# A change to a kernel

A Trainium2 kernel in raw Bass. Each change is traced through the code before it is run; then its result is given, and at the end why.

## The inputs

From the reference program:

~~~python
D_MODEL = 1024
BATCH = 1
SEQ = 512
DEPTH = 2
CHUNK = 64
Q_BLOCK = 128
N_A_LAYERS = DEPTH // 2
N_B_LAYERS = DEPTH - N_A_LAYERS
CONV_WIDTH = 31
D_FF = 4 * D_MODEL
N_HEADS = 8
QK_NOPE_DIM = 128
QK_ROPE_DIM = 64
QK_HEAD_DIM = QK_NOPE_DIM + QK_ROPE_DIM
V_HEAD_DIM = 128
Q_LORA_RANK = 384
KV_LORA_RANK = 256
ROPE_BASE = 10000.0
RMS_EPS = 1e-6
LN_EPS = 1e-5
DEPTH_2 = 1
DN_HEADS = 4
DN_HEAD_DIM = 128
DN_WIDTH = DN_HEADS * DN_HEAD_DIM
DN_QKV_WIDTH = 3 * DN_WIDTH
DN_CONV = 4
DN_CHUNK = 64
SWA_HEADS = 8
SWA_KV_HEADS = 2
SWA_HEAD_DIM = 64
SWA_GROUP = SWA_HEADS // SWA_KV_HEADS
SWA_WIDTH = SWA_HEADS * SWA_HEAD_DIM
SWA_KV_WIDTH = SWA_KV_HEADS * SWA_HEAD_DIM
WINDOW = 128
SWA_BLOCK = 128
REL_BUCKETS = 32
REL_MAX_DIST = 128
N_BRANCHES = 2
D_FF_2 = ((8 * D_MODEL // 3 + 255) // 256) * 256
D_IN = DN_QKV_WIDTH + DN_WIDTH + 2 * DN_HEADS + SWA_WIDTH + 2 * SWA_KV_WIDTH + N_BRANCHES * D_MODEL
EPS = 1e-6
_drawn_inputs = setup_inputs
def setup_inputs(seed=0):
    out = dict(first_inputs(seed))
    for name, value in second_inputs(seed + 1).items():
        if name != "x":
            out[name + "_2"] = value
    return out
def setup_inputs(seed=0):
    import zlib
    import numpy as np
    out = dict(_drawn_inputs(seed))
    spreads = {}
    factors = {'conv_b_pw1': 2.763,
     'conv_ln_b': 2.687,
     'mla_q_norm_g': 3.72,
     'attn_norm_2': 8.0,
     'dn_out_norm_2': 8.0,
     'swa_q_norm_2': 8.0,
     'swa_k_norm_2': 8.0,
     'swa_sinks_2': 200.0,
     'rel_bias_2': 23.291,
     'ffn_norm_2': 7.877}
    for name, (base, spread) in spreads.items():
        noise = np.random.default_rng([zlib.crc32(name.encode()), seed]).standard_normal(out[name].shape)
        drawn = base * np.exp(spread * noise) if base else spread * noise
        out[name] = __import__('jax').numpy.asarray(drawn.astype(out[name].dtype))
    for name, factor in factors.items():
        out[name] = (out[name] * factor).astype(out[name].dtype)
    return out
~~~

## The kernel

This version passes the check below. Parts that the changes do not touch are left out, as marked.

~~~python
import math
from contextlib import ExitStack
import concourse.bass as bass
from concourse import mybir
from concourse.alu_op_type import AluOpType as ALU
F32 = mybir.dt.float32
F32R = mybir.dt.float32r
ACT = mybir.ActivationFunctionType
AX_X = mybir.AxisListType.X
P = 128
SEQ = 512
TT = SEQ // P
# ... lines 13 to 18 left out
PE_TAPS, POOL_TAPS = 4, 7
# ... lines 20 to 33 left out
RELW = 3 * P
# ... lines 35 to 60 left out
START, WIDTH = {}, []
for _name, _w in (("pw1", [CW] * 8), ("pw2", [CW] * 4), ("ffn_0", [CW] * 32), ("latent", [CW] * 3),
                  ("uk", [512] * 4), ("uq", [768] * 6), ("uv", [512] * 4), ("wo", [CW] * 4),
# ... lines 64 to 67 left out
    START[_name] = len(WIDTH)
# ... lines 69 to 74 left out
BY_DVE = {c + i for c in LAST for i in range(3)} | {START["latent"] + 2, START["uq"]}
# ... lines 76 to 100 left out
def build(nc, A, out):
    ctx = ExitStack()
    with ctx:
# ... lines 104 to 111 left out
        xh = sb("xh", [P, DT, SEQ], F32R)
# ... lines 113 to 115 left out
        Y = sb("Y", [P, DT, SEQ])
        Z = sb("Z", [P, 16, SEQ])
# ... lines 118 to 151 left out
        rel_scratch = nc.dram_tensor("rel_scratch", (SW_H, P, RELW), F32, kind="Internal")
# ... lines 153 to 205 left out
        hi_ready, lo_ready, chunk_done = sem("hi_ready"), sem("lo_ready"), sem("chunk_done")
# ... lines 207 to 277 left out
        def pre_norms(i):
            first = (("ffn_pre", 0, xh, xl), ("kv_in", 0, xh, xl), ("ffn_pre", DT, xh, xl), ("attn_norm", 0, hh, hl),
                     ("ffn_norm", 0, xh, xl))[i]
# ... lines 281 to 301 left out
        def _(sp):
            def load(c, h=0):
                p, w = c % 2, WIDTH[c]
                if c >= 2:
                    sp.wait_ge(lo_ready, h * 2 + (c - 1))
                src = A["stream"][c, :, 0:w] if isinstance(h, int) else A["stream"][bass.ds(h * 2 + c, 1), :, 0:w]
                dst = wraw[:, p, 0:w]
                if not isinstance(h, int):
                    src = src.rearrange("a p n -> p (a n)")
                sp.dma_start(dst, src).then_inc(raw_loaded[p], 16)
# ... lines 312 to 324 left out
            for c, n in runs(2, N_CHUNK, (START["pw2"] + 2, START["ffn_1"] + 4)
# ... lines 326 to 345 left out
                if c == START["ffn_1"] + 4:
                    sp.wait_ge(rel_stored, 16 * SW_H)
                    sp.wait_ge(resid_half, DT * (MIX1 + 1))
                    for h in range(SW_H):
                        src = bass.AP(rel_scratch, h * P * RELW + P - 1, [[RELW - 1, P], [1, 2 * P]])
                        sp.dma_start(bias[:, h, :], src).then_inc(bias_loaded, 16)
# ... lines 352 to 365 left out
        def _(pool):
            def rest(c, h=0):
# ... lines 368 to 371 left out
                pool.tensor_tensor(wlo[:, p, 0:w], wraw[:, p, 0:w], whi[:, p, 0:w],
                                   ALU.subtract).then_inc(lo_ready, 1)
# ... lines 374 to 380 left out
            pool.wait_ge(lo_ready, 2)
# ... lines 382 to 406 left out
            def out_rest():
# ... lines 408 to 414 left out
                pool.tensor_tensor(wlo[:, p, CW // 2:CW], wraw[:, p, CW // 2:CW], whi[:, p, CW // 2:CW],
                                   ALU.subtract).then_inc(lo_ready, 1)
            for c, n in runs(DT + 2, N_CHUNK, [c + i for c in LAST for i in (0, 3)] +
                             [START["uq"] + 1, START["w_out"], START["w_out"] + 1]):
# ... lines 419 to 433 left out
        def _(act):
# ... lines 435 to 448 left out
            def square(stage, src, j=0):
# ... lines 450 to 452 left out
                act.activation(SQ[:, at % 2, :], src, ACT.Square).then_inc(squares_ready, 1)
# ... lines 454 to 460 left out
            def stats(stage, src, ready, n_feat, eps):
                for j in range(SQUARES[stage]):
                    ready(j)
                    square(stage, src(j), j)
                root(stage, n_feat, eps)
            def split_heads(name, dst, n=8, j0=0):
                for j in range(j0, j0 + n):
                    act.wait_ge(root_read, READS0[name] + j + 1)
                    act.activation(dst(j), NT[:, (SPLIT0[name] + j) % 2, :], ACT.Copy).then_inc(split_hi, 1)
            def root_table():
                act.preload_act_table_set("natural_log_exp_and_others")
            def boundary(i):
# ... lines 473 to 485 left out
                def high(s, j, half):
                    (name, at, hi, _), hi_sem, _, _ = pre_norms(i)[s]
                    act.wait_ge(resid_half, DT * i + DT // 2 * half + j // 2 + 1)
                    act.activation(hi[:, j, TOK[half]], resid[:, j, TOK[half]], ACT.Copy,
# ... lines 490 to 551 left out
            split_heads("mix0_pre", lambda j: xh[:, j, :], 4)
            first_weights(1, 0)
            split_heads("mix0_pre", lambda j: xh[:, j, :], 2, 4)
            first_weights(1, 1).then_inc(hi_ready, 1)
            split_heads("mix0_pre", lambda j: xh[:, j, :], 2, 6)
# ... lines 557 to 572 left out
            def conv_products(j, h=0):
                gated(act, j, h)
                for i in range(POOL_TAPS):
# ... lines 576 to 580 left out
                    src = shifted(PE_TAPS + i, j, h)
                    act.activation(product[i].unsqueeze(1), src.unsqueeze(1) if isinstance(h, int) else src, ACT.Copy,
# ... lines 583 to 598 left out
                    conv_products(j, h)
            for j in range(2):
                tap_weights(j, DT // 2 - 1)
                if j:
                    act.wait_ge(shift_summed, 1)
                    step(act.activation(ps[:, SHIFT, :], ps[:, SHIFT, :], ACT.Copy, scale=1.0 / P))
                    act.activation(RS[:, :], ps[:, SHIFT, :], ACT.Copy).then_inc(shift_ready, 1)
                sigmoid(j, DT // 2 - 1)
                head(c0 + j + DT)
                conv_products(j, DT // 2 - 1)
            root_table()
            for j in range(DT):
                if j < DT - 1:
                    act.wait_ge(tile_shifted, j + 1)
                else:
                    act.wait_ge(conv_ready, DT)
                square("ln", Y[:, j, :], j)
            act.wait_ge(rest_summed, 1)
            act.activation(NT[:, 0, :], ps[:, REST_MEAN, :], ACT.Square, scale=1.0 / D).then_inc(rest_squared, 1)
            act.activation(RS[:, :], ps[:, REST_MEAN, :], ACT.Copy, scale=1.0 / D).then_inc(mean_ready, 1)
            act.wait_ge(var_ready, 1)
            step(act.activation(ps[:, ROOT, :], ps[:, SUMS, :], ACT.Ln, bias=eps_ln))
            act.activation(ps[:, ROOT, :], ps[:, ROOT, :], ACT.Exp, scale=-0.5).then_inc(root_ready, 1)
            base = SPLIT0["ln"]
            for j in range(DT):
                act.wait_ge(root_read, READS0["ln"] + j + 1)
                if j >= 2:
                    act.wait_ge(split_done, base + j - 1)
                step(act.activation(NT[:, (base + j) % 2, :], Y[:, j, :], ACT.Silu,
                                    scale=vec("ln_g", j), bias=vec("ln_b", j)))
                act.activation(hh[:, j, :], NT[:, (base + j) % 2, :], ACT.Copy).then_inc(split_hi, 1)
            root_table()
            c0 = START["pw2"]
            boundary(MIX0)
            def ffn(layer):
                c0 = START[f"ffn_{layer}"]
                def block_of(b, n=8):
                    for j in range(n):
                        c = c0 + j
                        p = c % 2
                        first = isinstance(b, int) and b == 0
                        if j < 4:
                            emptied(act, c, b * 4)
                            if first and j == 1:
                                head(c + 2)
                            if not isinstance(b, int) or 4 * b + j >= 2:
                                act.wait_ge(hidden_ready, b * 4 + (16 * layer + j - 1))
                            t = Z[:, 2 * p:2 * p + 2, :]
                            act.activation(hh[:, 2 * j:2 * j + 2, :], t, ACT.Square)
                            act.activation(Z[:, 4 + 2 * p:6 + 2 * p, :], t, ACT.Square).then_inc(hidden_sq, 1)
                        if not (first and j < 2):
                            head(c + 2, b * 4)
                head(c0 + 2)
                pre_root_of(2 * layer)
                block_of(0)
                with act.Fori(1, FF_BLOCKS - 1) as b:
                    block_of(b)
                block_of(FF_BLOCKS - 1, 4)
                boundary(2 * layer + 1)
            ffn(0)
            def copy_pair(c, dst):
                multiplied(act, c)
                act.activation(dst, ps[:, pair(c):pair(c) + 2, :], ACT.Copy).then_inc(pair_free[c % 2], 1)
            pre_root_of(FFN0)
            c0 = START["latent"]
            emptied(act, c0)
            for j in range(2):
                square("kv", E[:, j, :], j)
            head(c0 + 3)
            root("kv", KV_LORA, eps_rms)
            split_heads("kv", lambda j: xh[:, j, :], 2)
            emptied(act, c0 + 1)
            square("q", E[:, 3, :], 0)
            head(c0 + 4)
            emptied(act, c0 + 2)
            square("q", E[:, 4, :], 1)
            c = START["uk"]
            copy_pair(c, Z[:, 0:2, :])
            head(c + 2)
            square("q", E[:, 5, :], 2)
# ... lines 679 to 688 stand in the diff
                copy_pair(START["uq"] + m, (SQ[:, :, :], rope_raw)[m] if m < 2 else Y[:, 2 * m - 4:2 * m - 2, :])
                head(START["uq"] + m + 2)
            act.wait_ge(roped, 5)
            for m in range(4):
                c = START["uv"] + m
                multiplied(act, c)
                act.activation(V[:, :, m * 256:(m + 1) * 256],
                               ps[:, pair(c):pair(c) + 2, :].rearrange("p b (t n) -> p (b t) n", n=256),
                               ACT.Copy).then_inc(pair_free[c % 2], 1)
                if m < 2:
                    head(c + 2)
            head(START["wo"])
            head(START["wo"] + 1)
            def attend(n_keys, scale, group, dst):
                def back(it):
                    nk = n_keys(it)
                    act.wait_ge(probs_turned, it + 1)
                    if it >= 2:
                        act.wait_ge(pv_done, it - 1)
                    act.activation(SQ[:, it % 2, 0:nk], ps[:, TURN[it % 2], 0:nk], ACT.Copy).then_inc(probs_back, 1)
                def output(g):
                    act.wait_ge(pv_done, group * (g + 1))
                    act.activation(dst(g), ps[:, OUTPUT[g % 2], :], ACT.Copy).then_inc(split_hi, 1)
                for it in range(32):
                    k, s = it % 8, ps[:, SCORE[it % 4], 0:n_keys(it)]
                    act.wait_ge(max_ready, it + 1)
                    act.activation(s, s, ACT.Exp, scale=scale, bias=col("neg_max", k),
                                   accum_out=col("row_sum", k)).then_inc(probs_ready, 1)
                    if it >= 2:
                        back(it - 2)
                    if it - 3 >= group and (it - 3) % group == 0:
                        output((it - 3) // group - 1)
                back(30)
                back(31)
                output(32 // group - 1)
            attend(lambda n: (n % 4 + 1) * P, QKD ** -0.5, 4, lambda g: hh[:, g, :])
            boundary(MIX1)
            ffn(1)
            head(START["sq"] + 1)
            pre_root_of(FFN1)
            emptied(act, START["sk"])
            square("swa_k0", Y[:, 4, :])
            emptied(act, START["sq"])
            square("swa_q0", Y[:, 0, :])
            split_heads("attn2", lambda j: xh[:, j, :], 4)
            head(START["sv_ba"])
            split_heads("attn2", lambda j: xh[:, j, :], 4, 4)
            square("swa_k1", Y[:, 6, :])
            square("swa_q1", Y[:, 1, :])
            root("swa_k0", SW_D, eps_rms)
            root("swa_q0", SW_D, eps_rms)
            head(START["qkv"])
            emptied(act, START["sq"] + 1)
            square("swa_q2", Y[:, 2, :])
            root("swa_k1", SW_D, eps_rms)
            root("swa_q1", SW_D, eps_rms)
            square("swa_q3", Y[:, 3, :])
            c = START["sv_ba"]
            multiplied(act, c)
            act.wait_ge(softplus_in, 1)
            act.activation(sv_tok.rearrange("p (b t n) -> p b t n", t=2, n=P), sv_ba[:, :, :, 0:P],
                           ACT.Copy).then_inc(pair_free[c % 2], 1)
            def beta_and_softplus():
                step(act.activation(cols("beta"), cols("beta"), ACT.Exp, scale=-1.0))
                step(act.activation(cols("beta"), cols("beta"), ACT.Ln, bias=1.0))
                act.activation(cols("beta"), cols("beta"), ACT.Exp, scale=-1.0).then_inc(ba_ready, 1)
                step(act.activation(cols("soft"), cols("dt_in"), ACT.Abs))
                step(act.activation(cols("soft"), cols("soft"), ACT.Exp, scale=-1.0))
                act.activation(soft_sum, cols("soft"), ACT.Ln, bias=1.0)
                act.activation(cols("a_exp"), cols("a_log"), ACT.Exp).then_inc(softplus_out, 1)
            def decays():
                act.wait_ge(decay_summed, 1)
                act.activation(cols("cum"), ps[:, STAT, 0:16], ACT.Copy)
                act.activation(cols("rev_exp"), ps[:, STAT, 16:32], ACT.Exp)
                act.activation(cum_exp, ps[:, STAT, 0:16], ACT.Exp).then_inc(decay_exps, 1)
            def unit_exps(u):
                act.wait_ge(max_ready, UNIT0 + u + 1)
                for h in range(2):
                    act.activation(unit_col("sink_exp", u, h), col("sinks", 2 * (u // 4) + h), ACT.Exp,
                                   bias=unit_col("neg_max", u, h))
                for h in range(2):
# ... lines 770 to 896 left out
                head(c + 2)
            def out_weights():
                c = START["w_out"]
                p = c % 2
                act.wait_ge(raw_loaded[p], 16 * (c // 2 + 1))
                act.activation(whi[:, p, 0:CW // 2], wraw[:, p, 0:CW // 2], ACT.Copy).then_inc(out_hi, 1)
                act.activation(whi[:, p, CW // 2:CW], wraw[:, p, CW // 2:CW], ACT.Copy).then_inc(hi_ready, 1)
            merge_gates(0)
            for i in range(DN_H):
                act.wait_ge(gated_ready, i + 1)
                act.activation(hh[:, 4 + i, :], ps[:, OUT_TURN + i, :], ACT.Copy).then_inc(split_hi, 1)
            merge_gates(1)
            merge_gates(2)
            merge_gates(3)
            for m in range(4):
                c = START["dn"] + m
                multiplied(act, c)
                if m < 2:
                    head(c + 2)
                if m == 2:
                    out_weights()
                act.wait_ge(merged_ready, m + 1)
                act.activation(xh[:, 2 * m:2 * m + 2, :], ps[:, pair(c):pair(c) + 2, :], ACT.Copy).then_inc(merged_hi, 1)
                if m == 3:
                    head(c + 2)
            root_table()
            def out_boundary():
                last = LAST[OUT]
                (name, at, hi, _), hi_sem, _, _ = pre_norms(OUT)[0]
                def added(m, half):
                    if m < 2 or half:
                        emptied(act, last - 3 + m)
                    else:
                        act.wait_ge(resid_half, DT * OUT + m - 1)
                def high(j, half):
                    added(j // 2, half)
                    act.activation(hi[:, j, TOK[half]], resid[:, j, TOK[half]], ACT.Copy,
                                   scale=vec(name, at + j)).then_inc(hi_sem, 1)
                def pre_square(m, tok):
                    act.activation(Z[:, 2 * m:2 * m + 2, tok], resid[:, 2 * m:2 * m + 2, tok],
                                   ACT.Square).then_inc(pre_sq, 1)
                for m in range(2):
                    head(last - 1 + m)
                    added(m, 0)
                    pre_square(m, slice(0, SEQ))
                added(2, 0)
                pre_square(2, TOK[0])
                act.wait_ge(half_done, 2 * OUT + 2)
                for j in range(DT):
                    high(j, 0)
                pre_square(3, TOK[0])
                head(last + 1)
                added(2, 1)
                pre_square(2, TOK[1])
                head(last + 2)
                for j in range(DT):
                    high(j, 1)
                pre_square(3, TOK[1])
            out_boundary()
            pre_root_of(OUT)
            head(START["ffn_2"] + 2)
            for c0, n, k0 in gated_blocks():
                for j in range(n):
                    c = c0 + j
                    gate, value = gate_and_value(c)
                    act.wait_ge(gate_scaled, k0 + j + 1)
                    act.activation(gate, gate, ACT.Silu).then_inc(gate_ready, 1)
                    if c > START["ffn_2"]:
                        head(c + 2)
                    act.wait_ge(hidden_raw, k0 + j + 1)
                    act.activation(in_form(c, hh[:, j, :]), value, ACT.Copy).then_inc(hidden_hi, 1)
                for j in range(n, n + 4):
                    multiplied(act, c0 + j)
                    head(c0 + j + 2)
        @block.vector
        def _(dve):
            steps = [0]
            def step(ins):
                steps[0] += 1
                ins.then_inc(dve_step, 1)
# ... lines 977 to 983 stand in the diff
                base = SPLIT0[name]
                def rest(j):
                    dve.wait_ge(split_hi, base + j + 1)
                    dve.tensor_tensor(lo(j), NT[:, (base + j) % 2, :], hi(j), ALU.subtract).then_inc(split_done, 1)
                for j in range(n):
                    if between and j:
                        between(j)
                    if base + j >= 2:
                        dve.wait_ge(split_done, base + j - 1)
                    dve.scalar_tensor_tensor(out=NT[:, (base + j) % 2, :], in0=src(j), scalar=gain(j),
# ... lines 994 to 999 stand in the diff
                dve.wait_ge(hi_ready, c + 1)
                dve.wait_ge(lo_ready, c)
                multiplied(dve, c - 2)
                dve.tensor_tensor(wlo[:, p, 0:w], wraw[:, p, 0:w], whi[:, p, 0:w], ALU.subtract).then_inc(lo_ready, 1)
            def boundary(i, full, evacuate):
                last = LAST[i]
                def evac(m, half):
                    c = last - 3 + m
                    if half:
                        multiplied(dve, c)
                    else:
                        dve.wait_ge(half_done, 2 * i + m - 1)
                    evacuate(m, half).then_inc(pair_free[c % 2] if half else evac_half, 1)
                def scale(j, half):
                    dve.scalar_tensor_tensor(out=Y[:, j, TOK[half]], in0=Y[:, j, TOK[half]], scalar=post_gain(i)(j),
                                             in1=POST[half], op0=ALU.mult, op1=ALU.mult).then_inc(scaled, 1)
                def add(m, half):
                    dve.wait_ge(scaled, 2 * DT * i + DT * half + 2 * m + 2)
                    r = resid[:, 2 * m:2 * m + 2, TOK[half]]
                    dve.tensor_tensor(r, r, Y[:, 2 * m:2 * m + 2, TOK[half]], ALU.add).then_inc(resid_half, 1)
                def low(s, j, half):
                    (name, at, hi, lo), hi_sem, lo_sem, base = pre_norms(i)[s]
                    dve.wait_ge(hi_sem, base + DT * half + j + 1)
                    dve.scalar_tensor_tensor(out=lo[:, j, TOK[half]], in0=resid[:, j, TOK[half]], scalar=vec(name, at + j),
                                             in1=hi[:, j, TOK[half]], op0=ALU.mult,
                                             op1=ALU.subtract).then_inc(lo_sem, 1)
                for m in range(2):
                    multiplied(dve, last - 3 + m)
                    full(m).then_inc(pair_free[(last - 3 + m) % 2], 1)
                    if m:
                        weights_low(last)
                    dve.wait_ge(post_sq, 8 * i + 2 * m + 2)
                    ins = dve.tensor_tensor(NT[:, m, :], SQ[:, 0, :], SQ[:, 1, :], ALU.add)
                    if m:
                        step(ins)
                        ins = dve.tensor_tensor(presum, NT[:, 0, :], NT[:, 1, :], ALU.add)
                    ins.then_inc(post_added, 1)
                evac(2, 0)
                dve.wait_ge(post_added, 3 * i + 2)
                dve.wait_ge(post_sq, 8 * i + 5)
                for n in range(2):
                    ins = dve.tensor_tensor(presum[:, TOK[0]], presum[:, TOK[0]], sq_half[:, n, :], ALU.add)
                    if n == 0:
                        step(ins)
                ins.then_inc(post_added, 1)
                evac(3, 0)
                dve.wait_ge(post_root, 2 * i + 1)
                scale(0, 0)
                scale(1, 0)
                evac(2, 1)
                scale(2, 0)
                scale(3, 0)
                add(0, 0)
                add(1, 0)
                weights_low(last + 1)
                low(0, 0, 0)
                low(0, 1, 0)
                scale(4, 0)
                scale(5, 0)
                add(2, 0)
                low(0, 2, 0)
                low(0, 3, 0)
                evac(3, 1)
                scale(6, 0)
                scale(7, 0)
                add(3, 0)
                for j in range(4, DT):
                    low(0, j, 0)
                weights_low(last + 2)
                if i == FFN0:
                    for j in range(DT):
                        low(1, j, 0)
                dve.wait_ge(post_root, 2 * i + 2)
                for m in range(2):
                    scale(2 * m, 1)
                    scale(2 * m + 1, 1)
                    add(m, 1)
                for m in range(2):
                    low(0, 2 * m, 1)
                    low(0, 2 * m + 1, 1)
# ... lines 1080 to 1087 left out
                for half in range(2):
                    dve.wait_ge(pre_sq, DT * i + DT // 2 * (half + 1))
                    for n in (4, 2, 1):
# ... lines 1091 to 1094 left out
                        if (n, half, i) == (4, 0, FFN0):
                            weights_low(last + 3)
# ... lines 1097 to 1110 left out
            def between_splits(j):
                if j == 0:
                    first_weights_low(0, slice(0, CW // 2), lambda: dve.wait_ge(first_hi, 1), first_lo)
                if j == 3:
                    first_weights_low(0, slice(CW // 2, CW), lambda: dve.wait_ge(hi_ready, 1), lo_ready)
            norm_split("mix0_pre", lambda j: resid[:, j, :], lambda j: vec("mix_pre", j),
                       lambda j: xh[:, j, :], lambda j: xl[:, j, :], between=between_splits)
            first_weights_low(1, slice(0, CW), lambda: dve.wait_ge(hi_ready, 2), lo_ready)
# ... lines 1119 to 1222 left out
            def out_of(m, half, c):
                return Y[:, 2 * m:2 * m + 2, TOK[half]], half_bank(c, half)
            def mix_boundary(i):
                def full(m):
                    c = LAST[i] - 3 + m
                    if i == MIX0:
                        for n in range(2):
                            ins = dve.tensor_scalar(Y[:, 2 * m + n, :], ps[:, pair(c) + n, :], vec("b_pw2", 2 * m + n),
                                                    None, ALU.add)
                        return ins
                    return dve.tensor_copy(Y[:, 2 * m:2 * m + 2, :], ps[:, pair(c):pair(c) + 2, :])
                def half_of(m, half):
                    c = LAST[i] - 3 + m
                    if i == MIX0:
                        for n in range(2):
                            ins = dve.tensor_scalar(Y[:, 2 * m + n, TOK[half]], half_bank(c, half)[:, n, :],
                                                    vec("b_pw2", 2 * m + n), None, ALU.add)
                        return ins
                    y, x = out_of(m, half, c)
                    return dve.tensor_copy(y, x)
                boundary(i, full, half_of)
            def ffn(layer):
                c0 = START[f"ffn_{layer}"]
                def block_of(b, n=8):
                    for j in range(n):
                        c = c0 + j
                        p = c % 2
                        multiplied(dve, c, b * 4)
                        if j < 4:
                            t = Z[:, 2 * p:2 * p + 2, :]
                            if isinstance(b, int) and b == 0 and j < 2:
                                for half in range(2):
                                    ins = dve.scalar_tensor_tensor(out=t[:, :, TOK[half]], in0=half_bank(c, half),
                                                                   scalar=0.0, in1=rs_pair(TOK[half]), op0=ALU.max,
                                                                   op1=ALU.mult)
                            else:
                                ins = dve.scalar_tensor_tensor(out=t, in0=ps[:, 2 * p:2 * p + 2, :], scalar=0.0,
                                                               in1=rs_pair(), op0=ALU.max, op1=ALU.mult)
                            ins.then_inc(pair_free[p], 1)
                            dve.wait_ge(hidden_sq, b * 4 + (16 * layer + j + 1))
                            dve.tensor_tensor(hl[:, 2 * j:2 * j + 2, :], Z[:, 4 + 2 * p:6 + 2 * p, :],
                                              hh[:, 2 * j:2 * j + 2, :], ALU.subtract).then_inc(hidden_ready, 1)
                        else:
                            y = Y[:, 2 * (j - 4):2 * (j - 4) + 2, :]
                            if isinstance(b, int) and b == 0:
                                ins = dve.tensor_copy(y, ps[:, 2 * p:2 * p + 2, :])
                            else:
                                ins = dve.tensor_tensor(y, y, ps[:, 2 * p:2 * p + 2, :], ALU.add)
                            ins.then_inc(pair_free[p], 1)
                def full(m):
                    c = c0 + 28 + m
                    y, x = Y[:, 2 * m:2 * m + 2, :], ps[:, pair(c):pair(c) + 2, :]
                    return dve.tensor_tensor(y, y, x, ALU.add)
                def half_of(m, half):
                    y, x = out_of(m, half, c0 + 28 + m)
                    return dve.tensor_tensor(y, y, x, ALU.add)
                dve.wait_ge(pre_root, 2 * layer + 1)
                block_of(0)
                with dve.Fori(1, FF_BLOCKS - 1) as b:
                    block_of(b)
                block_of(FF_BLOCKS - 1, 4)
                boundary(2 * layer + 1, full, half_of)
            def normed_halves(c, dst):
                multiplied(dve, c)
                for half in range(2):
                    ins = dve.tensor_tensor(dst[:, :, TOK[half]], half_bank(c, half), rs_pair(TOK[half]), ALU.mult)
                ins.then_inc(pair_free[c % 2], 1)
            def normed_pair(c, dst, bank=None):
                multiplied(dve, c)
                at = pair(c) if bank is None else bank
                dve.tensor_tensor(dst, ps[:, at:at + 2, :], rs_pair(), ALU.mult).then_inc(pair_free[c % 2], 1)
            dve.wait_ge(split_done, SPLIT0["ln"] + DT)
            mix_boundary(MIX0)
            ffn(0)
            dve.wait_ge(pre_root, FFN0 + 1)
            dve.wait_ge(rel_stored, 16 * SW_H)
            normed_halves(START["latent"], E[:, 0:2, :])
            normed_halves(START["latent"] + 1, E[:, 2:4, :])
            norm_split("kv", lambda j: E[:, j, :], lambda j: vec("kv_norm", j), lambda j: xh[:, j, :],
                       lambda j: xl[:, j, :], 2)
# ... lines 1303 to 1309 stand in the diff
            def rope(r, src, dsts):
                dve.wait_ge(rotated, r + 1)
                step(dve.tensor_tensor(NT[:, 0, :], ps[:, 6 + r % 2, :], sin_t, ALU.mult))
                step(dve.tensor_tensor(NT[:, 1, :], src, cos_t, ALU.mult))
                for n, (dst, p) in enumerate(dsts):
                    ins = dve.tensor_tensor(dst, NT[p, 0, :], NT[p, 1, :], ALU.add)
                    if n < len(dsts) - 1:
                        step(ins)
                ins.then_inc(roped, 1)
                dve.wait_ge(roped, r + 1)
            rope(0, E[:, 2, :], [(E[0:ROPE, 4, :], slice(0, ROPE)), (E[ROPE:P, 5, :], slice(ROPE, P))])
            for r in range(4):
                rope(r + 1, SQ[:, r, :] if r < 2 else rope_raw[:, r - 2, :], [(E[:, r, :], slice(0, P))])
            def attend(n_keys, group, name):
                def output(g):
                    dve.wait_ge(split_hi, SPLIT0[name] + g + 1)
                    dve.tensor_tensor(hl[:, g, :], ps[:, OUTPUT[g % 2], :], hh[:, g, :],
                                      ALU.subtract).then_inc(split_done, 1)
                def marked(ins):
                    steps[0] += 1
                    ins.then_inc(dve_step, 1)
                    return steps[0]
                for it in range(34):
                    k, bank = it % 8, SCORE[it % 4]
                    now, before = it < 32, it >= 2
                    nk = n_keys(it) if now else 0
                    kb = (it - 2) % 8
                    if now:
                        dve.wait_ge(scores_ready, it + 1)
                        masked = marked(dve.memset(ps[0:DN_CH, bank, nk - DN_CH:nk], -BIG))
                    if before:
                        dve.wait_ge(probs_ready, it - 1)
                    if now:
                        dve.wait_ge(dve_step, masked)
                        largest = marked(dve.reduce_max(col("max", k), ps[:, bank, 0:nk], AX_X))
                    if before:
                        inverted = marked(dve.reciprocal(col("row_sum", kb), col("row_sum", kb)))
                    if now:
                        dve.wait_ge(dve_step, largest)
                        dve.tensor_scalar(col("neg_max", k), col("max", k), -(QKD ** -0.5), None,
                                          ALU.mult).then_inc(max_ready, 1)
                    if before:
                        dve.wait_ge(dve_step, inverted)
                        if it >= 4:
                            dve.wait_ge(probs_turned, it - 3)
                        nb = n_keys(it - 2)
                        dve.tensor_scalar(NT[:, it % 2, 0:nb], ps[:, SCORE[(it - 2) % 4], 0:nb], col("row_sum", kb),
                                          None, ALU.mult).then_inc(probs_scaled, 1)
                    if it - 4 >= group and (it - 4) % group == 0:
                        output((it - 4) // group - 1)
                output(32 // group - 1)
            attend(lambda n: (n % 4 + 1) * P, 4, "heads")
            mix_boundary(MIX1)
            ffn(1)
            dve.wait_ge(pre_root, FFN1 + 1)
            normed_halves(START["sk"], Y[:, 4:8:2, :])
            normed_halves(START["sq"], Y[:, 0:2, :])
            norm_split("attn2", lambda j: resid[:, j, :], lambda j: vec("attn_norm", j),
                       lambda j: xh[:, j, :], lambda j: xl[:, j, :],
                       between=lambda j: normed_pair(START["sq"] + 1, Y[:, 2:4, :]) if j == 7 else None)
            def by_tile(name):
                return cols(name).rearrange("p (t n) -> p t n", n=DN_H)
            def all_tiles(name):
                return cols(name).unsqueeze(1).to_broadcast([P, TT, DN_H])
            def query_norm(i):
                take_root(f"swa_q{i}")
                dve.scalar_tensor_tensor(out=Y[:, i, :], in0=Y[:, i, :], scalar=vec("swa_q"),
                                         in1=ps[:, STAT_BANKS[f"swa_q{i}"][1], :],
                                         op0=ALU.mult, op1=ALU.mult).then_inc(root_read, 1)
            def key_norm(i):
                take_root(f"swa_k{i}")
                rt = STAT_BANKS[f"swa_k{i}"][1]
                up, down = Y[:, 4 + 2 * i, :], Y[:, 5 + 2 * i, :]
                dve.memset(down[0:SW_D, :], 0.0)
                step(dve.scalar_tensor_tensor(out=down[SW_D:P, :], in0=up[SW_D:P, :], scalar=vec("swa_k")[SW_D:P, :],
                                              in1=ps[SW_D:P, rt, :], op0=ALU.mult, op1=ALU.mult))
                step(dve.scalar_tensor_tensor(out=up[0:SW_D, :], in0=up[0:SW_D, :], scalar=vec("swa_k")[0:SW_D, :],
                                              in1=ps[0:SW_D, rt, :], op0=ALU.mult, op1=ALU.mult))
                dve.memset(up[SW_D:P, :], 0.0).then_inc(root_read, 1)
            def unit_begin(u):
# ... lines 1390 to 1416 left out
            def dn_tap(s, back):
                c = slot_chunk(s)
                w = vec("dn_conv", 12 * (DN_TAPS - 1 - back) + s)
                src, dst = ps[:, slot_bank(s), 0:SEQ - back], Z[:, s, back:SEQ]
                if back:
                    dve.wait_ge(dn_taps_done, 3 * s + back)
                    ins = dve.scalar_tensor_tensor(out=dst, in0=src, scalar=w, in1=dst, op0=ALU.mult, op1=ALU.add)
                else:
# ... lines 1425 to 1428 left out
                    ins = dve.tensor_scalar(dst, src, w, None, ALU.mult)
# ... lines 1430 to 1598 left out
            for m in range(4):
# ... lines 1600 to 1607 left out
                dve.tensor_tensor(xl[:, 2 * m:2 * m + 2, :], term, xh[:, 2 * m:2 * m + 2, :],
# ... lines 1609 to 1613 left out
            def out_boundary():
                last = LAST[OUT]
                (name, at, hi, lo), hi_sem, lo_sem, base = pre_norms(OUT)[0]
# ... lines 1617 to 1625 left out
                def low(j, half):
                    dve.wait_ge(hi_sem, base + DT * half + j + 1)
                    dve.scalar_tensor_tensor(out=lo[:, j, TOK[half]], in0=resid[:, j, TOK[half]], scalar=vec(name, at + j),
                                             in1=hi[:, j, TOK[half]], op0=ALU.mult,
# ... lines 1630 to 1632 left out
                weights_low(last)
# ... lines 1634 to 1638 left out
                weights_low(last + 1)
                add_half(3, 1)
                weights_low(last + 2)
# ... lines 1642 to 1669 left out
        def _(pe):
# ... lines 1671 to 1679 left out
            def start_chunk(c, h=0):
                pe.wait_ge(lo_ready, h * 2 + (c + 1))
                if c >= 2:
                    pe.wait_ge(pair_free[c % 2], h + c // 2)
            def passes(hi, lo, whi_, wlo_):
                return ((whi_, hi), (whi_, lo), (wlo_, hi))
            def project(c, hi, lo, h=0, k_tiles=DT, k0=0, need=None, second=None, second_need=None,
# ... lines 1687 to 1693 left out
                for n, k in order:
# ... lines 1695 to 1698 left out
                    if n and second:
                        hi, lo = second
# ... lines 1701 to 1705 left out
                    for q, (wt, xt) in enumerate(passes(hi, lo, whi, wlo)):
# ... lines 1707 to 1709 left out
            def project_half(c, half, hi, lo, need=None, second=None, second_need=None, midway=None):
# ... lines 1711 to 1715 left out
                for n, k in order:
                    if midway and (n, k) == midway[0]:
                        midway[1]()
                    if n and second:
                        hi, lo = second
# ... lines 1721 to 1725 left out
                    for q, (wt, xt) in enumerate(passes(hi, lo, whi, wlo)):
# ... lines 1727 to 1742 left out
            def boundary(i, hi, lo):
# ... lines 1744 to 1748 left out
                project_half(last - 1, 0, hi, lo)
                project_half(last, 0, hi, lo, midway=((1, 0), lambda: post_sums(i, 0, (0,))))
                project_half(last - 1, 1, hi, lo, midway=((1, 0), lambda: post_sums(i, 0, (3, 4))))
                project_half(last, 1, hi, lo, midway=((1, 4), lambda: post_sums(i, 1, (0, 1, 2))))
                hi, lo = sets[0][0][2:]
# ... lines 1754 to 1757 left out
                for half in range(2):
                    project_half(last + 1, half, hi, lo, need=need(0, half),
                                 midway=((0, 4), lambda: post_sums(i, 1, (3, 4))) if half == 0 else None)
                    project_half(last + 2, half, hi, lo, second=sets[1][0][2:] if two else None,
# ... lines 1762 to 1766 left out
            def project_tokens(c, k_tiles, n_out, need=None, hooks={}):
# ... lines 1768 to 1770 left out
                for t in range(TT):
# ... lines 1772 to 1774 left out
                    for k in range(k_tiles):
                        if need and t == 0:
                            need(k)
                        for q, (xt, wt) in enumerate(((xh, whi), (xh, wlo), (xl, whi))):
# ... lines 1779 to 1786 left out
            def first_need(k):
                if k == 0:
                    pe.wait_ge(first_lo, 1)
                if k == DT // 2:
                    pe.wait_ge(lo_ready, 1)
                ready(k)
            project(c0, xh, xl, need=first_need, start=False)
# ... lines 1794 to 1808 left out
            for j in range(DT - 1):
                project(c0 + 1 + j, xh, xl, hooks={(0, 4): lambda: taps(j % 2, j // 2),
# ... lines 1811 to 1842 left out
            def ffn(layer):
                c0 = START[f"ffn_{layer}"]
                def block_of(b, first=0, n=8):
                    for j in range(first, 4):
                        project(c0 + j, xh, xl, b * 4)
# ... lines 1848 to 1858 left out
            pe.wait_ge(lo_ready, c + 3)
            project(c + 2, hh, hl, hooks={(0, 4): latent_sums, (1, 2): lambda: stats("kv")}, start=False,
                    bank=LATENT_BANK)
            def turn_rope(r):
                if r == 0:
                    emptied(pe, START["uq"])
                if r == 2:
                    emptied(pe, START["uq"] + 1)
# ... lines 1867 to 1870 left out
            for m in range(4):
                project(START["uk"] + m, xh, xl, k_tiles=2, need=operand("kv") if m == 0 else None)
# ... lines 1873 to 1879 left out
            for m in range(6):
                project(START["uq"] + m, xh, xl, k_tiles=3, k0=2, need=operand("q") if m == 0 else None,
# ... lines 1882 to 1987 left out
            def slot(s, hooks):
                c, n = slot_chunk(s), s % 2
                if n == 0:
                    pe.wait_ge(lo_ready, c + 1)
# ... lines 1992 to 2003 left out
                for m in range(3 * DT):
# ... lines 2005 to 2008 left out
                    wt, xt = passes(xh, xl, whi, wlo)[m % 3]
# ... lines 2010 to 2048 left out
            def side(n):
                for i in range(side_at[0], side_at[0] + n):
                    j, r = i // 36, i % 36
                    c, p = START["side"] + j, (START["side"] + j) % 2
                    if r < 24:
                        if r == 0:
                            pe.wait_ge(lo_ready, c + 1)
# ... lines 2056 to 2058 left out
                        hi, lo = xh, xl
                    else:
# ... lines 2061 to 2065 left out
                        hi, lo = hh, hl
                    wt, xt = passes(hi, lo, whi, wlo)[r % 3]
# ... lines 2068 to 2183 left out
            project(c, xh, xl, hooks={(0, 4): lambda: chunk_out(2 * TT - 2), (1, 0): lambda: with_state(2 * TT - 1),
                                      (1, 4): lambda: chunk_out(2 * TT - 1)})
            project(c + 1, xh, xl, hooks={(0, 7): lambda: turn_out(0), (1, 1): lambda: turn_out(1),
                                          (1, 3): lambda: turn_out(2), (1, 5): lambda: turn_out(3)})
            project(c + 2, xh, xl)
            project(c + 3, xh, xl)
# ... lines 2190 to 2192 left out
            def out_need(k):
# ... lines 2194 to 2196 left out
                if k == DT // 2:
                    pe.wait_ge(lo_ready, c + 1)
            pe.wait_ge(pair_free[c % 2], c // 2)
            project(c, xh, xl, need=out_need, start=False)
            project(c + 1, xh, xl)
            project_half(c + 2, 0, xh, xl)
            project_half(c + 3, 0, xh, xl)
            project_half(c + 2, 1, xh, xl)
            project_half(c + 3, 1, xh, xl)
# ... lines 2206 to 2209 left out
            for half in range(2):
                project_half(c + 4, half, xh, xl, need=lambda k: pe.wait_ge(lo_sem, base + DT * half + k + 1),
                             midway=((0, 6), pre_sums) if half else None)
                project_half(c + 5, half, xh, xl)
            for c0, n, k0 in gated_blocks():
                for j in range(0 if k0 else 2, n):
                    project(c0 + j, xh, xl)
                for m in range(4):
                    project(c0 + n + m, hh, hl, k_tiles=n, need=(lambda k: emptied(pe, c0 + k)) if m == 0 else None)
def pack(inputs):
# ... lines 2220 to 2247 left out
    c, w = START["uq"], a["mla_w_uq"][0].reshape(Q_LORA, NH, QKD)
# ... lines 2249 to 2330 left out
def kernel(**inputs):
# ... lines 2332 to 2336 left out
    A = {n: nc.dram_tensor(n, v.shape, F32, kind="ExternalInput").ap() for n, v in arrays.items()}
# ... lines 2338 to 2341 left out
~~~

## The check

Each version is built for the chip and then run in the instruction-level simulator with its race detector on. The run must end, and the outputs must be finite and agree with the reference within bounds. A version can fail by a data race, a semaphore race, a deadlock, NaN or inf, wrong values, a read of memory that it has not written, or a refusal by the build. The simulator fills memory that was never written with NaN and refuses most reads of bytes that still belong to an earlier tile.

## Change 1, to the kernel above

~~~diff
--- before.py
+++ after.py
@@ -679,10 +679,10 @@
             copy_pair(c + 1, Z[:, 2:4, :])
             head(c + 3)
             root("q", Q_LORA, eps_rms)
-            split_heads("q", lambda j: xh[:, 2 + j, :], 1)
+            split_heads("q", lambda j: xh[:, 2 + j, :], 2)
             head(c + 4)
-            split_heads("q", lambda j: xh[:, 2 + j, :], 2, 1)
             copy_pair(c + 2, Z[:, 4:6, :])
+            split_heads("q", lambda j: xh[:, 2 + j, :], 1, 2)
             copy_pair(c + 3, Z[:, 6:8, :])
             head(c + 5)
             for m in range(6):
@@ -977,7 +977,7 @@
                 dve.wait_ge(dve_step, steps[0])
             def take_root(stage):
                 dve.wait_ge(root_ready, STAGE_NO[stage] + 1)
-            def norm_split(name, src, gain, hi, lo, n=8, between=None):
+            def norm_split(name, src, gain, hi, lo, n=8, between=None, ahead_of_last_low=None):
                 if between:
                     between(0)
                 take_root(name)
@@ -994,6 +994,8 @@
                                              in1=ps[:, ROOT, :], op0=ALU.mult, op1=ALU.mult).then_inc(root_read, 1)
                     if j:
                         rest(j - 1)
+                if ahead_of_last_low:
+                    ahead_of_last_low()
                 rest(n - 1)
             def weights_low(c):
                 p, w = c % 2, WIDTH[c]
@@ -1303,7 +1305,7 @@
             normed_pair(START["latent"] + 2, E[:, 4:6, :], LATENT_BANK)
             norm_split("q", lambda j: E[:, 3 + j, :], lambda j: vec("q_norm", j), lambda j: xh[:, 2 + j, :],
                        lambda j: xl[:, 2 + j, :], 3,
-                       between=lambda j: weights_low(START["uq"]) if j == 2 else None)
+                       ahead_of_last_low=lambda: weights_low(START["uq"]))
             dve.wait_ge(split_done, SPLIT0["q"] + 3)
             dve.wait_ge(tables_loaded, 16)
             step(dve.memset(E[:, 4:6, :], 0.0))
~~~

### Trace

1. Hunks in order.
   - ACT, "q" split: one head, `head(c + 4)`, two heads, `copy_pair(c + 2)` becomes two heads, `head(c + 4)`, `copy_pair(c + 2)`, one head. Touches xh[:,2..4], NT, whi, Z[:,4:6], PSUM pair of uk+2; split_hi, hi_ready, pair_free.
   - `norm_split` signature gains `ahead_of_last_low=None`.
   - `norm_split` body calls it after the loop, before `rest(n - 1)`.
   - DVE "q" call: `weights_low(START["uq"])` moves from before the j=2 multiply to after `rest(1)`. Touches wlo, wraw, whi; lo_ready.

2. Chunk numbers. With c = START["uk"] and `("uk", [512] * 4), ("uq", [768] * 6)`, `c + 4` is START["uq"], so `head(c + 4)` feeds `weights_low(START["uq"])`. The width is 768 through `WIDTH[c]` as before. START["uq"] is still in `BY_DVE`, and exactly one DVE call does it.

3. Split handshake, with b = SPLIT0["q"] and r = READS0["q"].
   - DVE j=0 writes NT[b%2], root_read r+1. j=1 writes the other slot, root_read r+2, then `rest(0)` waits split_hi b+1.
   - ACT split 0 waits r+1 and gives split_hi b+1; split 1 waits r+2 and gives b+2. Neither needs uq weights.
   - DVE j=2 first waits split_done `base + j - 1` = b+1, given by `rest(0)`, then writes NT[b%2] and root_read r+3. `rest(1)` waits split_hi b+2, already reachable.
   Is slot b%2 overwritten while still read? split_done b+1 follows the completed `rest(0)`, which waited for ACT's split 0. Both readers are done.

4. Can the moved weights call lock ACT and DVE? DVE now waits `dve.wait_ge(hi_ready, c + 1)` before `rest(2)`. ACT reaches `head(uq)` after split 1, which needs only r+2, issued by DVE ahead of weights_low. DVE's next waits are lo_ready uq, from the chunk uk+3 residual, and `multiplied(dve, c - 2)`, chunk uk+2 on PE. Neither needs `rest(2)` on the printed lines.
   After the head, ACT does `copy_pair(c + 2)`, waiting for uk+2 multiplied, then split 2 waits r+3, already issued before weights_low. split_hi b+3 follows and DVE's `rest(2)` passes. No cycle between these two.

5. Could PE be stuck in uk+2, making the later split 2 unreachable? `start_chunk` for uk+2 wants lo_ready uk+3 and `pair_free[c % 2]`, freed by `copy_pair(c, Z[:, 0:2, :])`. `need=operand("kv")` is only at m=0; "q" operands are first asked at uq, `need=operand("q") if m == 0`. The rest of the uk loop is in lines left out; on what is printed uk+2 does not require the third q head. For uk+3, `copy_pair(c + 1, Z[:, 2:4, :])` has freed its pair earlier. At uq PE wants lo_ready uq+1 from weights_low, pair_free from copy_pair(uk+2), and the q operands: all issued without a uq product.

6. Is wlo overwritten too early? Its slot uq%2 was last used by uk+2; `multiplied(dve, c - 2)` precedes the subtract. whi is complete by hi_ready uq+1. wraw may be reloaded for uq+2 only after `sp.wait_ge(lo_ready, h * 2 + (c - 1))` = uq+1, the increment of that same subtract.

7. Semaphore order. lo_ready has Pool and DVE as incrementers. DVE waits lo_ready uq, so every earlier increment has landed before its own; Pool's run starts again at `START["uq"] + 1`. The start of its body is left out but unaltered. hi_ready, split_hi are ACT's; split_done and root_read are DVE's here. pair_free order for uk+2 and uk+3 among copies is unchanged.

8. PSUM and buffers. DVE reads ROOT for j=2 earlier than before, yet after `take_root`, so the root exists; its next writer depends on root_read or later stages. ACT reads pair(uk+2) after `multiplied(act, c)`. Copy to Z[:,4:6] now precedes split 2; the two earlier uk copies already wrote Z here after `pre_root_of(FFN0)`, and no printed reader of old Z lies between. xh[:,4] is written later, not earlier, and its reader waits through operand("q").

9. Does rope overtake the deferred `rest(2)`? `dve.wait_ge(split_done, SPLIT0["q"] + 3)` stands before the memset of E[:,4:6] and before rope writes NT. It covers `rest(2)`'s NT read. The j=2 read of E[:,5] completed before root_read r+3 let ACT's split 2 run, which `rest(2)` awaited. The Trainium skill's Vector page says program order alone does not make same-engine read-after-write safe; here semaphores do it, `rest(2)` reading NT after split_hi b+3.

10. Other callers. "kv", "mix0_pre" and "attn2" leave the new argument None. The operands of the moved instructions are the former ones, SBUF or PSUM on ACT and DVE.

11. Weighing. No fault is met. The riskiest point is DVE waiting in weights_low before `rest(2)` while ACT puts the third head behind copy_pair(uk+2); it closes because ACT's `head(c + 4)` needs only two heads and `root_read` r+3 is issued before weights_low. Unseen lines of the uk loop leave a small residue. Forecast: the version passes.

Verdict before the run: it passes the check (chance of passing: 93 in 100).

### Result

The version failed with a semaphore race.

~~~text
SemaphoreRace: Pool (I-791) increments semaphore 103:lo_ready from 52 to 53 and is not ordered after SP (I-16038)'s wait for it >= 52, which can be met by DVE (I-4699) (incremented it to 52) and also by this update: on hardware the wait may pass after either.
~~~

## Trying a fix

By the printed list START["uq"] is 51. DVE's `weights_low` of chunk 51 takes `lo_ready` from 51 to 52; Pool's remainder of chunk 52 takes it to 53. SP's wait for 52 is `c - 1` in `load(53)`. Before the change, DVE gave the third "q" `root_read` after that subtract. ACT's third split waited for it and preceded `head(c + 5)`, so `hi_ready` 53, on which Pool's part likely waits, followed DVE's increment. The line moved to `ahead_of_last_low` puts this `root_read` first, so ACT and Pool can overtake DVE. Step 7 checked only DVE after Pool. The repair is to put DVE's increment ahead of Pool's. A wait in ACT before `head(c + 5)` does it with both moves kept; Pool's loop body is unprinted.

~~~diff
--- before.py
+++ after.py
@@ -685,4 +685,5 @@
             split_heads("q", lambda j: xh[:, 2 + j, :], 1, 2)
             copy_pair(c + 3, Z[:, 6:8, :])
+            act.wait_ge(lo_ready, START["uq"] + 1)
             head(c + 5)
             for m in range(6):
~~~

ACT now gives `hi_ready` 53 only after `lo_ready` 52, so Pool's increment to 53 follows DVE's. The new risk is a deadlock: DVE's subtract needs `hi_ready` 52, `lo_ready` 51 and chunk 49 multiplied, and ACT has by then issued `head(c + 4)`, the needed copies and the splits. None waits for `head(c + 5)`. Pool relying on `hi_ready` is unprinted, and another lost order could remain; both weigh little. Chance of passing: 88 in 100.

The patched version passed the check.

The patched version passed, which bears out the likely wait of Pool on `hi_ready` 53, a guess at left-out lines; it was not run on a chip. The patch cures the fault and keeps both moves. It gives up ACT's freedom to prepare chunk 52's high part before DVE's uq subtract is done. Pool could instead wait for `lo_ready` 52 before its `pool.tensor_tensor` for chunk 52 in `rest`; that was not run.

## Why change 1 failed

The deciding rule: for a wait for at least a count, an increment it did not count, but by which it can also be met in place of a counted one, must be ordered after the wait or after the increments it counted. Before the change DVE's program order and ACT's last "q" split gave that order. By the code a chip could be harmed (not run): SP could reload `wraw[:, 1]` under DVE's read, and PE's `start_chunk` wait could pass before `wlo` is written.

The trace in hindsight. Step 7 stopped short. Its sentence "DVE waits lo_ready uq, so every earlier increment has landed before its own" holds, but it orders only the increments up to 51 before DVE's. Nothing in it orders Pool's increment for chunk 52 after DVE's: "Pool's run starts again" names a program position on another queue, not an order.

Step 6 inherits the error: "the increment of that same subtract" assumes that only DVE can raise the count to uq+1. Step 5 assumes the same of PE's wait.

Step 4 had already placed `root_read` r+3 ahead of `weights_low`, but traced that path only for deadlock. Following it on through `split_heads("q", ..., 1, 2)`, `copy_pair(c + 3)` and `head(c + 5)` would have shown no printed wait for DVE's increment. The "no fault" of step 11 does not stand.

To carry over. When a change moves one engine's increment of a counter shared by several engines, check that the next engine's increment is still ordered after it or after the waits that count it, not only that the moved one follows its predecessors. Here that order ran indirectly, through a different semaphore on the instruction behind it.
